# Transformer block with windowed attention, a gated unit and top-2 expert routing

A Trainium2 kernel in Tile, and a series of changes to it. Each change is traced through the code, then its result is given.

The kernel handles 1024 tokens in two halves of 512: it normalises `x`, projects it with `w_in`, runs windowed attention with sinks and a bias table beside a spatial gating branch, and adds the result to `x` through `w_o`. It then ranks tokens per expert, gathers their rows from `h2d`, runs the expert matmuls in blocks of 128 tokens and combines the two expert rows per token in a last loop. The operands of most matmuls are split by ACT and DVE into a high and a low part, and in `mm3` PE adds three products per pair in a PSUM bank. A `Jobs` list holds split and matmul steps with hooks for attention, bias loads and routing, and a `Ring` issues weight loads ahead. Tiles share slots by tag (`big` has 7, PSUM has 8), and the framework's tracking of tile accesses sets the waits between engines.

## The inputs

The reference program's inputs, by name, type and shape:

~~~text
x: float32 [1, 1024, 1024]
c: float32 [1, 1024]
positions: int32 [1, 1024]
rel_bias: float32 [32, 8]
w_ada: float32 [1, 1024, 6144]
b_ada: float32 [1, 6144]
norm1_g: float32 [1, 1024]
w_in: float32 [1, 1024, 3840]
sinks: float32 [1, 8]
gm_ln_g: float32 [1, 512]
gm_ln_b: float32 [1, 512]
gm_w_s: float32 [1, 4, 128, 128]
gm_b_s: float32 [1, 4, 128]
p_a: float32 [1, 512, 1024]
p_b: float32 [1, 512, 1024]
w_o: float32 [1, 1024, 1024]
norm2_g: float32 [1, 1024]
w_router_g: float32 [1, 1024, 4]
b_router_g: float32 [1, 4]
w_router_e: float32 [1, 1024, 32]
b_router_e: float32 [1, 32]
w_gate: float32 [1, 32, 1024, 512]
w_up: float32 [1, 32, 1024, 512]
w_down: float32 [1, 32, 512, 1024]
final_g: float32 [1024]
~~~

## The kernel

This version passes the check below. Parts that the changes do not touch are left out, as marked.

~~~python
import math
from contextlib import ExitStack
import numpy as np
import concourse.bass as bass
import concourse.tile as tile
from concourse import mybir
from concourse.bass import ds
from concourse._compat import with_exitstack
F32 = mybir.dt.float32
F32R = mybir.dt.float32r
BF16 = mybir.dt.bfloat16
I32 = mybir.dt.int32
U32 = mybir.dt.uint32
AF = mybir.ActivationFunctionType
OP = mybir.AluOpType
AX = mybir.AxisListType
P = 128
D = 1024
T = 1024
HT = 512
NEG = -1e30
EPS = 1e-6
NE = 32
FE = 512
TW = 288
OOB = 1 << 20
N_OVF = 2
def _bucket(n):
    n = np.maximum(np.asarray(n), 0)
    nf = np.maximum(n, 1).astype(np.float32)
    large = 16 + (np.log(nf / np.float32(16)) / np.float32(math.log(8.0)) * np.float32(16)).astype(np.int32)
    return np.where(n < 16, n, np.minimum(large, 31))
BUCKETS = _bucket(np.arange(129))
THRESHOLDS = [int(np.argmax(BUCKETS >= i)) for i in range(1, 32)]
class Ring:
    def __init__(self, bufs):
        self.bufs, self.items, self.tiles, self.issued = bufs, [], {}, 0
    def add(self, load):
        self.items.append(load)
        return len(self.items) - 1
    def upto(self, n):
        while self.issued <= min(n, len(self.items) - 1):
            self.tiles[self.issued] = self.items[self.issued]()
            self.issued += 1
    def get(self, n):
        self.upto(n + self.bufs - 1)
        return self.tiles[n]
class Jobs:
    def __init__(self, ahead):
        self.jobs, self.ahead = [], ahead
    def add(self, split=None, mm=None, after=None):
        self.jobs.append([split, mm, [after] if after else []])
        return len(self.jobs) - 1
    def hook(self, i, fn):
        self.jobs[i][2].append(fn)
    def run(self):
        done = 0
# ... lines 58 to 67 left out
def block_kernel(ctx: ExitStack, tc: tile.TileContext, x, c, positions, rel_bias, w_ada, b_ada,
# ... lines 69 to 74 left out
    PE, DVE, ACT, POOL, SP = nc.tensor, nc.vector, nc.scalar, nc.gpsimd, nc.sync
    def f(ap):
        return ap.bitcast(F32)
    keep = ctx.enter_context(tc.tile_pool(name="keep", bufs=1))
    big = ctx.enter_context(tc.tile_pool(name="big", bufs=7))
    psum = ctx.enter_context(tc.tile_pool(name="psum", bufs=8, space=bass.MemoryType.PSUM))
    dram = ctx.enter_context(tc.tile_pool(name="dram", bufs=1, space=bass.MemoryType.DRAM))
    ctx.enter_context(tc.manual_schedule())
    uid = [0]
    def nm(s):
        uid[0] += 1
        return f"{s}_{uid[0]}"
    def bigt(shape, dt=F32):
        return big.tile([P] + shape, dt, name=nm("big"), tag="big")
    def bank(shape=(512,)):
        t = psum.tile([P] + list(shape), F32, name=nm("ps"), tag="ps", padded_shape=None) if False else \
            psum.tile([P] + list(shape), F32, name=nm("ps"), tag="ps")
        return t
    def bcast(ap_row, n):
        return bass.AP(tensor=ap_row.tensor, offset=ap_row.offset, ap=[[0, P], [1, n]])
    def mm3(ps, lh, ll, rh, rl, start, stop):
        PE.matmul(ps, lh, rh, start=start, stop=False)
        PE.matmul(ps, lh, rl, start=False, stop=False)
        PE.matmul(ps, ll, rh, start=False, stop=stop)
    biasd = dram.tile([9, P * 3072], F32, name="biasd")
    x1d = dram.tile([T, D], F32, name="x1d")
    h2d = dram.tile([T, D], F32, name="h2d")
    tabd = dram.tile([P, TW], I32, name="tabd")
    yd = dram.tile([2 * T, D], F32, name="yd")
    tab_rows = tabd.rearrange("p (w o) -> (p w) o", o=1)
    jp = keep.tile([P, P], I32, name="jp")
    POOL.iota(jp, pattern=[[1, P]], base=0, channel_multiplier=-1)
    ident = keep.tile([P, P], F32, name="ident")
    DVE.tensor_scalar(ident, jp, 0.0, None, op0=OP.is_equal)
    ones = keep.tile([P, P], F32, name="ones")
    DVE.memset(ones, 1.0)
    eps_c = keep.tile([P, 1], F32, name="eps_c")
    DVE.memset(eps_c, EPS)
    prow = keep.tile([P, 1], F32, name="prow")
    POOL.iota(prow, pattern=[[0, 1]], base=0, channel_multiplier=1, allow_small_or_imprecise_dtypes=True)
    lgs = keep.tile([P, 8, 4], F32, name="lgs")
    mx8 = keep.tile([P, 8, 8], F32, name="mx8")
    wts = keep.tile([P, 8, 2], F32, name="wts")
    tok_sb = keep.tile([P, TW], I32, name="tok_sb")
    tab_sb = keep.tile([P, TW], I32, name="tab_sb")
    ovf_i = keep.tile([1, 2, P], I32, name="ovf_i")
    tot_i = keep.tile([1, 1], I32, name="tot_i")
    p1 = ExitStack()
    pc = p1.enter_context(tc.tile_pool(name="p1c", bufs=1))
    st = p1.enter_context(tc.tile_pool(name="p1st", bufs=2))
    hl = p1.enter_context(tc.tile_pool(name="p1hl", bufs=3))
    xw = p1.enter_context(tc.tile_pool(name="p1xw", bufs=5))
    sm = p1.enter_context(tc.tile_pool(name="p1sm", bufs=2))
    NST = 2
    tri_b = pc.tile([P, P], BF16, name="tri_b")
    DVE.tensor_scalar(tri_b, jp, 0.0, None, op0=OP.is_gt)
    ones_b = pc.tile([P, P], BF16, name="ones_b")
    DVE.memset(ones_b, 1.0)
    iota32 = pc.tile([P, NE], F32, name="iota32")
    POOL.iota(iota32, pattern=[[1, NE]], base=0, channel_multiplier=0, allow_small_or_imprecise_dtypes=True)
    ebase = pc.tile([P, NE], F32, name="ebase")
    DVE.tensor_scalar(ebase, iota32, 1024.0, None, op0=OP.mult)
    c16 = pc.tile([16, P], F32, name="c16")
    SP.dma_start(c16[0:8], c.rearrange("o (k p) -> (o k) p", p=P))
    SP.dma_start(c16[8:16], norm1_g.rearrange("o (k p) -> (o k) p", p=P))
    pos2 = pc.tile([93, 2, 11], I32, name="pos2")
    for i in range(2):
        SP.dma_start(pos2[:, i], bass.AP(tensor=positions.tensor, offset=positions.offset + i, ap=[[11, 93], [1, 11]]))
    rb = pc.tile([P, 32, 8], F32, name="rb")
# ... lines 144 to 152 left out
    def load_x(h):
        t = bigt([4, D])
        for i in range(4):
            SP.dma_start(t[:, i], x[h * HT + i * P:h * HT + i * P + P, :])
        xh[h] = t
    acc_of = {}
    def acc_init(c0):
        a = sm.tile([P, 512], F32, name=nm("acc"), tag="acc", bufs=2)
        POOL.memset(a, 0.0)
        SP.dma_start(a[0:1, :], b_ada[:, c0:c0 + 512])
        acc_of[c0] = a
    def acc_k(c0, raw, k, kk):
        a = acc_of[c0]
        DVE.scalar_tensor_tensor(a, raw[:, kk], cs[:, k:k + 1], a, op0=OP.mult, op1=OP.add)
# ... lines 167 to 173 left out
    cs = pc.tile([P, 8], F32, name="cs")
    ACT.activation(cs, pcol[:, 0:8], AF.Silu)
    n1c = pc.tile([P, 8], F32, name="n1c")
    DVE.tensor_copy(n1c, pcol[:, 8:16])
    Gc = pc.tile([P, 8], F32, name="Gc")
    sh1c = pc.tile([P, 8], F32, name="sh1c")
    def bias_fast():
        rt = bigt([8, 384])
        POOL.memset(rt, NEG)
        i = 128
        while i < 256:
            b = int(BUCKETS[255 - i])
            n = 1
            while i + n < 256 and int(BUCKETS[255 - i - n]) == b:
                n += 1
            POOL.tensor_copy(rt[:, :, i:i + n], rb[:, b, :].unsqueeze(2).to_broadcast([P, 8, n]))
            i += n
        POOL.dma_start(biasd[8].rearrange("(p f) -> p f", p=P), rt.rearrange("p a b -> p (a b)"))
    def hi_lo_int(src, hi, lo, tmp):
        DVE.tensor_scalar(tmp, src, 16, None, op0=OP.arith_shift_right)
        DVE.tensor_copy(hi, tmp)
        DVE.tensor_scalar(tmp, src, 65535, None, op0=OP.bitwise_and)
        DVE.tensor_copy(lo, tmp)
    ph = pc.tile([93, 2, 2, 11], F32, name="ph")
    pti = pc.tile([93, 2, 11], I32, name="pti")
    hi_lo_int(pos2, ph[:, 0], ph[:, 1], pti)
    pd = pc.tile([93, 2, 11], F32, name="pd")
    DVE.tensor_tensor(pd, ph[:, :, 1], ph[:, :, 0], op=OP.subtract)
    DVE.scalar_tensor_tensor(pd[:, 0], pd[:, 0], 65536.0, pd[:, 1], op0=OP.mult, op1=OP.add)
    pok = pc.tile([93, 1], F32, name="pok")
    DVE.tensor_scalar(pd[:, 1], pd[:, 0], 1.0, None, op0=OP.is_equal)
    DVE.tensor_reduce(pok, pd[:, 1], axis=AX.X, op=OP.add)
    pflag = bank()
    PE.matmul(pflag[0:1, 0:1], pok, ones[0:93, 0:1], start=True, stop=True)
    flag_i = pc.tile([1, 1], I32, name="flag_i")
# ... lines 209 to 211 left out
    with tc.If(posflag > 0):
        ppad = dram.tile([1, 1152], I32, name="ppad")
# ... lines 214 to 219 left out
        DVE.scalar_tensor_tensor(val, kio, 127.0, val, op0=OP.is_le, op1=OP.mult)
        DVE.tensor_scalar(ngm, val, -NEG, NEG, op0=OP.mult, op1=OP.add)
        with tc.For_i(0, 8, 1) as b:
            gA = bigt([16, 256])
            bt = gA[:, 0:8].rearrange("p a b -> p (a b)")
            kh, kl, dh, dl, wr, bk, tm = (gA[:, 8 + i] for i in range(7))
            gi_ = sm.tile([P, 512], I32, name="gi_", tag="ht")
            gj_ = sm.tile([P, 2], I32, name="gj_", tag="gj_")
            ki, kt, qi, qt = gi_[:, 0:256], gi_[:, 256:512], gj_[:, 0:1], gj_[:, 1:2]
            gq = sm.tile([P, 2], F32, name="gq", tag="gq")
            qh, ql = gq[:, 0:1], gq[:, 1:2]
            src = positions[:, ds(b * 128, 128)]
            SP.dma_start(qi, src.rearrange("o (p w) -> (o p) w", w=1))
            src = ppad[:, ds(b * 128, 256)]
            SP.dma_start(ki, bass.AP(tensor=src.tensor, offset=src.offset, ap=[[0, P], [1, 256]]))
            hi_lo_int(qi, qh, ql, qt)
            hi_lo_int(ki, kh, kl, kt)
            DVE.tensor_scalar(dh, kh, qh, -1.0, op0=OP.subtract, op1=OP.mult)
            DVE.tensor_scalar(dl, kl, ql, -1.0, op0=OP.subtract, op1=OP.mult)
            DVE.tensor_scalar(wr, dh, 32768.0, -65536.0, op0=OP.is_ge, op1=OP.mult)
            DVE.tensor_tensor(wr, wr, dh, op=OP.add)
# ... lines 241 to 249 left out
            for h in range(8):
                o = bt[:, 256 * h:256 * h + 256]
                DVE.tensor_copy(o, ngm)
                for j in range(32):
                    DVE.tensor_scalar(tm, bk, float(j), rb[:, j, h:h + 1], op0=OP.is_equal, op1=OP.mult)
                    DVE.tensor_tensor(tm, tm, val, op=OP.mult)
                    DVE.tensor_tensor(o, o, tm, op=OP.add)
            dst = biasd[ds(b, 1)]
            for g in range(2):
                SP.dma_start(bass.AP(tensor=dst.tensor, offset=dst.offset + 127 + g * 4 * 384,
                                     ap=[[3071, P], [384, 4], [1, 256]]),
                             bt[:, 1024 * g:1024 * g + 1024].rearrange("p (h k) -> p h k", h=4))
    posf = SP.value_load(flag_i[0:1, 0:1], min_val=0, max_val=1)
    rowd = [dram.tile([1, D], F32, name=f"rowd{i}") for i in range(4)]
    RW = {}
    def rows_load():
        for i, tg in enumerate(("ra", "rb", "rc")):
            t = sm.tile([P, D], F32, name=nm(tg), tag=tg, bufs=1)
# ... lines 268 to 271 left out
    def st_tile(shape):
        return st.tile([P] + shape, F32, name=nm("st"), tag="st")
    def w_half(c0, kh):
        def load():
            t = st_tile([4, 256])
            SP.dma_start(t, w_in[512 * kh:512 * kh + 512, c0:c0 + 256].rearrange("(k p) n -> p k n", p=P))
            return t
        return load
    def w_full(c0):
        def load():
            t = st_tile([8, 256])
            SP.dma_start(t, w_in[:, c0:c0 + 256].rearrange("(k p) n -> p k n", p=P))
            return t
        return load
    def w_pab(c0):
        def load():
            t = st_tile([8, 256])
            for i, w in enumerate((p_a, p_b)):
                SP.dma_start(t[:, 4 * i:4 * i + 4], w[:, c0:c0 + 256].rearrange("(k p) n -> p k n", p=P))
            return t
        return load
    def w_ow(n, kh):
        def load():
            t = st_tile([4, 512])
            SP.dma_start(t, w_o[512 * kh:512 * kh + 512, 512 * n:512 * n + 512].rearrange("(k p) n -> p k n", p=P))
            return t
        return load
    def w_ada_p(c0, kh):
# ... lines 300 to 305 left out
        return load
    def split_to(hi, lo, src):
        ACT.copy(hi, src)
        DVE.tensor_tensor(lo, src, f(hi), op=OP.subtract)
    def split_piece(raw):
        hi = hl.tile([P] + list(raw.shape[1:]), F32R, name=nm("hi"), tag="hi")
        lo = hl.tile([P] + list(raw.shape[1:]), F32R, name=nm("lo"), tag="lo")
        split_to(hi, lo, raw)
        return hi, lo
    hT, qT, KH, KL, VV, UV, Y, M = {}, {}, {}, {}, {}, {}, {}, {}
    def x_norm(h):
        t = xh[h]
        ss = sm.tile([P, 4], F32, name=nm("ss"), tag="ss")
        for i in range(4):
            junk = xw.tile([P, D], F32, name=nm("junk"), tag="xw")
            ACT.activation(junk, t[:, i], AF.Square, accum_out=ss[:, i:i + 1])
        ACT.activation(ss, ss, AF.Sqrt, bias=eps_c, scale=1.0 / D)
        DVE.reciprocal(ss, ss)
        for i in range(4):
            DVE.tensor_scalar(t[:, i], t[:, i], ss[:, i:i + 1], None, op0=OP.mult)
    def hT_alloc(h):
        hT[h] = (bigt([8, HT], F32R), bigt([8, HT], F32R))
# ... lines 328 to 333 left out
    def hT_ev(h, k):
        ps = xps.pop((h, k))
        ht = sm.tile([P, HT], F32, name=nm("ht"), tag="ht")
        DVE.tensor_scalar(ht, ps, Gc[:, k:k + 1], sh1c[:, k:k + 1], op0=OP.mult, op1=OP.add)
        split_to(hT[h][0][:, k], hT[h][1][:, k], ht)
    def ada_cols(half):
        for c0, isG in ((D + 512 * half, True), (512 * half, False)):
            for k in range(8):
                acc_k(c0, raw_ada[c0], k, k)
            ps = bank()
            for i in range(4):
                PE.matmul(ps[:, i:i + 1], acc_of[c0][:, i * P:i * P + P], ones[:, 0:1], start=True, stop=True)
            s = slice(4 * half, 4 * half + 4)
            if isG:
                DVE.scalar_tensor_tensor(Gc[:, s], ps[:, 0:4], 1.0, n1c[:, s], op0=OP.add, op1=OP.mult)
            else:
                DVE.tensor_copy(sh1c[:, s], ps[:, 0:4])
    def section_jobs(load_list, nk_of, moving, evac):
        banks = {}
        nlast = load_list[-1]
        for (ri, k0, nk) in load_list:
            for kk in range(0, nk, 2):
                slot = {}
                def split(ri=ri, kk=kk, slot=slot):
                    slot["p"] = split_piece(ring.get(ri)[:, kk:kk + 2])
                def mm(k0=k0, kk=kk, slot=slot):
                    hi, lo = slot["p"]
                    if not banks:
                        banks[0], banks[1] = bank(), bank()
                    for s in range(2):
                        for q in range(2):
                            k = k0 + kk + q
                            mh, ml = moving(k)
                            mm3(banks[s], hi[:, q, s * P:s * P + P], lo[:, q, s * P:s * P + P], mh, ml,
                                k == 0, k == nk_of - 1)
                j = jobs.add(split, mm)
        for s in range(2):
            jobs.hook(j, lambda s=s: evac(s, banks[s]))
        return j
    def mov_h(h):
        return lambda k: (hT[h][0][:, k], hT[h][1][:, k])
    kvprev = pc.tile([P, 4, P], F32R, name="kprev")
    vprev = pc.tile([P, 2, P], F32R, name="vprev")
# ... lines 377 to 388 left out
    def evac_q(h, pi):
        def ev(s, ps):
            h0 = 4 * pi + 2 * s
            q = qT[h]
            a, b = slice(0, 64), slice(64, 128)
            ACT.copy(q[a, h0], ps[a])
            ACT.copy(q[b, h0 + 1], ps[b])
            DVE.tensor_tensor(q[b, h0], ps[a], f(q[a, h0]), op=OP.subtract)
            DVE.tensor_tensor(q[a, h0 + 1], ps[b], f(q[b, h0 + 1]), op=OP.subtract)
        return ev
    vtmp = {}
    def evac_kv(h):
        def ev(s, ps):
            if s == 0:
                k4 = KH[h][:, :, P:640]
                a, b = slice(0, 64), slice(64, 128)
                for g, own, oth in ((0, a, b), (1, b, a)):
                    ACT.copy(k4[own, 2 * g], ps[own])
                    ACT.copy(k4[oth, 2 * g], ps[own])
                    DVE.tensor_tensor(k4[own, 2 * g + 1], ps[own], f(k4[own, 2 * g]), op=OP.subtract)
                    DVE.tensor_tensor(k4[oth, 2 * g + 1], ps[own], f(k4[own, 2 * g]), op=OP.subtract)
            else:
                vt = sm.tile([P, HT], F32, name=nm("ht"), tag="ht")
                ACT.copy(vt, ps)
                vtmp[h] = vt
        return ev
    def v_nat(h):
        ps = bank((4, P))
        for b in range(4):
            PE.transpose(ps[:, b], vtmp[h][:, b * P:b * P + P], ident)
        v = VV[h]
        psv = ps.rearrange("p b (g n) -> p b g n", g=2)
        for g in range(2):
            ACT.copy(v[:, 1:5, g, 0:64], psv[:, :, g])
            DVE.tensor_tensor(v[:, 1:5, g, 64:128], psv[:, :, g], f(v[:, 1:5, g, 0:64]), op=OP.subtract)
        if h == 0:
            POOL.tensor_copy(kvprev, f(KH[h][:, :, 512:640]))
            POOL.tensor_copy(vprev, f(v[:, 4]))
    snk = pc.tile([P, 8], F32, name="snk")
    SP.dma_start(snk, bcast(sinks, 8))
    A_ = {}
    def bias_load(h, b, g):
        blk = 4 * h + b
        src = biasd[ds(8 + posf * (blk - 8), 1)]
        t = sm.tile([P, 4, 256], F32, name=nm("bias"), tag="rc", bufs=1)
        SP.dma_start(t, bass.AP(tensor=src.tensor, offset=src.offset + 127 + g * 4 * 384,
                                ap=[[3071, P], [384, 4], [1, 256]]))
        A_["bias", h, b, g] = t
    def attn_qk(h, b, g):
        s = xw.tile([P, 4, 256], F32, name=nm("s"), tag="xw")
        bt = A_.pop(("bias", h, b, g))
        for jj in range(2):
            ps = bank((2, 256))
            for j in range(2):
                hd = 4 * g + 2 * jj + j
                q = qT[h][:, hd, b * P:b * P + P]
                PE.matmul(ps[:, j], q, KH[h][:, 2 * g, b * P:b * P + 256], start=True, stop=False)
                PE.matmul(ps[:, j], q, KH[h][:, 2 * g + 1, b * P:b * P + 256], start=False, stop=True)
            DVE.scalar_tensor_tensor(s[:, 2 * jj:2 * jj + 2], ps, 0.125, bt[:, 2 * jj:2 * jj + 2],
                                     op0=OP.mult, op1=OP.add)
        if h == 0 and b == 0:
            DVE.memset(s[:, :, 0:P], NEG)
        m = sm.tile([P, 4, 4], F32, name=nm("m"), tag="m", bufs=3)
        DVE.tensor_reduce(m[:, 0], s, axis=AX.X, op=OP.max)
        DVE.tensor_tensor(m[:, 0], m[:, 0], snk[:, 4 * g:4 * g + 4], op=OP.max)
        DVE.tensor_tensor(m[:, 1], snk[:, 4 * g:4 * g + 4], m[:, 0], op=OP.subtract)
        DVE.tensor_scalar(m[:, 0], m[:, 0], -1.0, None, op0=OP.mult)
        for j in range(4):
            ACT.activation(s[:, j], s[:, j], AF.Exp, bias=m[:, 0, j:j + 1], accum_out=m[:, 2, j:j + 1])
        ACT.activation(m[:, 1], m[:, 1], AF.Exp)
        DVE.tensor_tensor(m[:, 2], m[:, 2], m[:, 1], op=OP.add)
        DVE.reciprocal(m[:, 3], m[:, 2])
        DVE.tensor_tensor(s, s, m[:, 3].unsqueeze(2).to_broadcast([P, 4, 256]), op=OP.mult)
        A_["p", h, b, g] = s
    def attn_t(h, b, g):
        p = A_.pop(("p", h, b, g))
        r = []
        hi = sm.tile([P, 2, 512], F32R, name=nm("pth"), tag="ra", bufs=1)
        lo = sm.tile([P, 2, 512], F32R, name=nm("ptl"), tag="rb", bufs=1)
        for hf in range(2):
            ps = bank((4, P))
            for j in range(4):
                PE.transpose(ps[:, j], p[:, j, hf * P:hf * P + P], ident)
            split_to(hi[:, hf], lo[:, hf], ps.rearrange("p a b -> p (a b)"))
            r.append((hi[:, hf], lo[:, hf]))
        A_["pt", h, b, g] = r
    def attn_pv(h, b, g):
        r = A_.pop(("pt", h, b, g))
        ps = bank()
        for hf in range(2):
            v = VV[h][:, b + hf, g]
            PE.matmul(ps, v, r[hf][0], start=(hf == 0), stop=False)
            PE.matmul(ps, v, r[hf][1], start=False, stop=(hf == 1))
        oc = sm.tile([64, 512], F32, name=nm("oc"), tag="oc", bufs=1)
        ACT.copy(oc, ps[64:128])
        o = sm.tile([P, 2, P], F32, name=nm("o"), tag="o", bufs=2)
        pv = ps[0:64].rearrange("p (a e n) -> p e a n", a=2, e=2)
        ov = oc.rearrange("p (a e n) -> p e a n", a=2, e=2)
        DVE.tensor_tensor(o[0:64], pv[:, 0], ov[:, 0], op=OP.add)
        DVE.tensor_tensor(o[64:128], pv[:, 1], ov[:, 1], op=OP.add)
        split_to(Y[h][0][:, 2 * g:2 * g + 2, b * P:b * P + P], Y[h][1][:, 2 * g:2 * g + 2, b * P:b * P + P], o)
    wsT = pc.tile([P, 4, P], F32, name="wsT")
    def gm_weights():
        ws = xw.tile([P, 4, P], F32, name="ws", tag="xw")
        POOL.dma_start(ws, gm_w_s[0].rearrange("g t s -> t g s"))
        msk = sm.tile([P, P], F32, name="msk", tag="acc", bufs=2)
# ... lines 495 to 497 left out
        for g in range(4):
            PE.transpose(ps[:, g], ws[:, g], ident)
        ACT.copy(wsT, ps)
    def uv_alloc(h):
        t = bigt([8, 512])
        UV[h] = (t[:, 0:4], t[:, 4:8])
    def y_alloc(h):
        Y[h] = (bigt([8, HT], F32R), bigt([8, HT], F32R))
    def evac_u(h, pi):
        def ev(s, ps):
            ACT.activation(UV[h][0][:, 2 * pi + s], ps, AF.Gelu_apprx_tanh)
        return ev
    def gv_jobs(h, pi, ri):
        banks = []
        for kk in range(0, 8, 2):
            slot = {}
            def split(kk=kk, slot=slot):
                slot["p"] = split_piece(ring.get(ri)[:, kk:kk + 2])
            def mm(kk=kk, slot=slot):
                hi, lo = slot["p"]
                if not banks:
                    banks.extend(bank() for _ in range(4))
                for tt in range(4):
                    for q in range(2):
                        k = kk + q
                        sl = slice(tt * P, tt * P + P)
                        mm3(banks[tt][:, 0:256], hT[h][0][:, k, sl], hT[h][1][:, k, sl], hi[:, q], lo[:, q],
                            k == 0, k == 7)
            j = jobs.add(split, mm)
        def ev():
            for tt in range(4):
                ACT.activation(UV[h][1][:, tt, 256 * pi:256 * pi + 256], banks[tt][:, 0:256], AF.Gelu_apprx_tanh)
        jobs.hook(j, ev)
        return j
    def gm_ln(h):
        v = UV[h][1]
        ln = xw.tile([P, 2, 512], F32, name=nm("ln"), tag="xw")
        POOL.dma_start(ln[:, 0], bcast(gm_ln_g, 512))
        POOL.dma_start(ln[:, 1], bcast(gm_ln_b, 512))
        lng, lnb = ln[:, 0], ln[:, 1]
        mv = sm.tile([P, 4, 2], F32, name=nm("mv"), tag="mv")
        rs = sm.tile([P, 4], F32, name=nm("rs"), tag="rs")
        for tt in range(4):
            bst = sm.tile([P, 6], F32, name=nm("bst"), tag="bst")
            DVE.bn_stats(bst, v[:, tt])
            DVE.bn_aggr(mv[:, tt], bst)
        ACT.activation(rs, mv[:, :, 1], AF.Sqrt, bias=eps_c)
        DVE.reciprocal(rs, rs)
        for tt in range(4):
            DVE.tensor_scalar(v[:, tt], v[:, tt], mv[:, tt, 0:1], rs[:, tt:tt + 1], op0=OP.subtract, op1=OP.mult)
            DVE.tensor_tensor(v[:, tt], v[:, tt], lng, op=OP.mult)
            DVE.tensor_tensor(v[:, tt], v[:, tt], lnb, op=OP.add)
    def gm_sv(h, g):
        u, v = UV[h]
        if g == 0:
            R["bs"] = xw.tile([P, 4, P], F32, name=nm("bsr"), tag="xw")
# ... lines 554 to 558 left out
        t = sm.tile([P, 4, P], F32, name=nm("ht"), tag="ht")
# ... lines 560 to 562 left out
    SG = {}
    def m_alloc(h):
        M[h] = (bigt([8, HT], F32R), bigt([8, HT], F32R))
    def evac_gate(h, dp, which):
        def ev(s, ps):
            if s == 0:
                SG[h, dp, which] = xw.tile([P, 2, HT], F32, name=nm("sg"), tag="xw")
            ACT.activation(SG[h, dp, which][:, s], ps, AF.Sigmoid)
        return ev
# ... lines 572 to 575 left out
            def split(kk=kk, slot=slot):
                slot["p"] = split_piece(ring.get(ri)[:, kk:kk + 2])
# ... lines 578 to 589 left out
                def eva():
                    for s in range(2):
                        sg = SG[h, dp, "a"][:, s]
                        DVE.tensor_tensor(sg, sg, banks[0][s], op=OP.mult)
# ... lines 594 to 602 left out
    wr = pc.tile([P, 8, 36], F32, name="wr")
    brt = pc.tile([P, 36], F32, name="brt")
# ... lines 605 to 608 left out
    oob = xw.tile([P, TW], I32, name="oob", tag="xw")
    POOL.memset(oob, OOB)
    POOL.dma_start(tabd, oob)
    cum = pc.tile([P, 2, NE], BF16, name="cum")
    aid = pc.tile([P, 16], I32, name="aid")
    POOL.iota(aid.rearrange("p (t k) -> p t k", k=2), pattern=[[256, 8], [1, 2]], base=0, channel_multiplier=2)
    X1, R = {}, {}
    def x1_part(t, n, ps):
        sl = slice(512 * n, 512 * n + 512)
        tm = sm.tile([P, 512], F32, name=nm("ht"), tag="ht")
        DVE.tensor_tensor(tm, ps, RW[0][:, sl], op=OP.mult)
        DVE.tensor_tensor(X1[t][:, sl], X1[t][:, sl], tm, op=OP.add)
    def r_norm(t):
        x1 = X1[t]
        rows = slice(t * P, t * P + P)
        h2 = xw.tile([P, D], F32, name=nm("h2"), tag="xw")
        ss = sm.tile([P, 1], F32, name=nm("rs"), tag="rs")
# ... lines 626 to 633 left out
    def r_tr(t):
        h2 = R[t]
        h2T = xw.tile([P, 8, P], F32, name=nm("h2T"), tag="xw")
# ... lines 637 to 642 left out
    def r_logit(t):
# ... lines 644 to 647 left out
        lg = sm.tile([P, 40], F32, name=nm("lg"), tag="lg")
        DVE.memset(lg[:, 36:40], NEG)
        DVE.tensor_tensor(lg[:, 0:36], ps[:, 0:36], brt, op=OP.add)
        g8 = sm.tile([P, 8], F32, name=nm("g8"), tag="g8")
        DVE.memset(g8, NEG)
        DVE.tensor_copy(g8[:, 0:4], lg[:, 0:4])
        gm = sm.tile([P, 8], F32, name=nm("gm"), tag="gm")
        gi = sm.tile([P, 8], U32, name=nm("gi"), tag="gi")
# ... lines 656 to 658 left out
        gf = sm.tile([P, 1], F32, name=nm("gf"), tag="gf")
        DVE.tensor_copy(gf, gi[:, 0:1])
        pen = sm.tile([P, 4], F32, name=nm("pen"), tag="pen")
        DVE.tensor_scalar(pen, iota32[:, 0:4], gf, None, op0=OP.is_equal)
        DVE.tensor_scalar(pen, pen, -NEG, NEG, op0=OP.mult, op1=OP.add)
        le = sm.tile([P, 4, 8], F32, name=nm("le"), tag="le")
# ... lines 665 to 668 left out
        ei = sm.tile([P, 8], U32, name=nm("ei"), tag="ei")
        DVE.max_index(ei, mx8[:, t], lef)
        ef = sm.tile([P, 2], F32, name=nm("ef"), tag="ef")
        DVE.tensor_copy(ef, ei[:, 0:2])
        oh = sm.tile([P, 2, NE], F32, name=nm("oh"), tag="oh")
        for k in range(2):
            DVE.tensor_scalar(oh[:, k], iota32, ef[:, k:k + 1], None, op0=OP.is_equal)
        Mb = sm.tile([P, NE], BF16, name=nm("Mb"), tag="Mb")
        DVE.tensor_tensor(Mb, oh[:, 0], oh[:, 1], op=OP.add)
        R[t] = (oh, Mb)
    def r_rank(t):
# ... lines 680 to 687 left out
        rk = sm.tile([P, NE], F32, name=nm("rk"), tag="rk")
        DVE.tensor_tensor(rk, ps[:, 0:NE], ebase, op=OP.add)
        sf = sm.tile([P, 2], F32, name=nm("sf"), tag="sf")
        jk = sm.tile([P, NE], F32, name=nm("jk"), tag="jk")
        for k in range(2):
            DVE.scalar_tensor_tensor(jk, rk, 1.0, oh[:, k], op0=OP.mult, op1=OP.mult, accum_out=sf[:, k:k + 1])
        si = sm.tile([P, 3, 2], I32, name=nm("si"), tag="si")
# ... lines 695 to 702 left out
    def start_half(h):
        for kh in range(2):
            for i, c0 in enumerate((0, 256, 512)):
                rq[h, i, kh] = ring.add(w_half(c0, kh))
# ... lines 707 to 712 left out
    def q_jobs(h, kh):
        for i in range(3):
            for kk in range(0, 4, 2):
                slot = {}
                def split(i=i, kk=kk, slot=slot):
                    slot["p"] = split_piece(ring.get(rq[h, i, kh])[:, kk:kk + 2])
                def mm(i=i, kk=kk, slot=slot):
                    hi, lo = slot["p"]
                    if (h, i) not in qbanks:
                        qbanks[h, i] = [bank(), bank()]
                    for s in range(2):
                        for q in range(2):
                            k = 4 * kh + kk + q
                            mm3(qbanks[h, i][s], hi[:, q, s * P:s * P + P], lo[:, q, s * P:s * P + P],
                                hT[h][0][:, k], hT[h][1][:, k], k == 0, k == 7)
                j = jobs.add(split, mm)
            if kh == 1:
                ev = evac_q(h, i) if i < 2 else evac_kv(h)
                for s in range(2):
                    jobs.hook(j, lambda i=i, s=s, ev=ev: ev(s, qbanks[h, i][s]))
        return j
# ... lines 734 to 744 left out
    def second_cols():
# ... lines 746 to 752 left out
        gm_weights()
    jobs.hook(jq, second_cols)
    def later_chunk(c0):
        ria, rib = ring.add(w_ada_p(c0, 0)), ring.add(w_ada_p(c0, 1))
        def split_a():
            t = ring.get(ria)
            for k in range(4):
                acc_k(c0, t, k, k)
        def split_b():
            t = ring.get(rib)
            for k in range(4):
                acc_k(c0, t, 4 + k, k)
        def mm():
            ps = bank()
            PE.matmul(ps, ones, acc_of[c0], start=True, stop=True)
            w, o = divmod(c0, D)
            w -= 2
            sl = slice(o, o + 512)
            row = sm.tile([1, 2, 512], F32, name=nm("row"), tag="row", bufs=1)
            if w == 2:
                SP.dma_start(row[:, 1], norm2_g[:, sl])
                DVE.scalar_tensor_tensor(row[:, 0], ps[0:1], 1.0, row[:, 1], op0=OP.add, op1=OP.mult)
            else:
                DVE.tensor_copy(row[:, 0], ps[0:1])
            POOL.dma_start(rowd[w][:, sl], row[:, 0])
        jobs.add(split_a)
        jobs.add(split_b)
        jobs.add(None, mm)
    def half(h):
        units = [(b, g) for b in range(4) for g in range(2)]
        jv = q_jobs(h, 1)
        for n in range(2):
            pass
        jobs.hook(jv, lambda: bias_load(h, 0, 0))
        first = len(jobs.jobs)
        ada = [2 * D + 512 * i for i in range(8)] if h == 0 else []
        for pi in range(2):
            j = section_jobs([(ring.add(w_full(768 + 256 * pi)), 0, 8)], 8, mov_h(h), evac_u(h, pi))
            if pi == 0:
                jobs.hook(first, lambda: v_nat(h))
            if ada:
                later_chunk(ada.pop(0))
        for pi in range(2):
            j = gv_jobs(h, pi, ring.add(w_full(1280 + 256 * pi)))
            if ada:
                later_chunk(ada.pop(0))
        jobs.hook(j, lambda: gm_ln(h))
        for dp in range(4):
            for w, base in (("a", 1792), ("b", 2816)):
                j = section_jobs([(ring.add(w_full(base + 256 * dp)), 0, 8)], 8, mov_h(h), evac_gate(h, dp, w))
                if dp == 0 and w == "a":
                    for g in range(4):
                        jobs.hook(j, lambda g=g: gm_sv(h, g))
                if ada:
                    later_chunk(ada.pop(0))
            if dp == 0:
                ja = j
            j = pab_jobs(h, dp, ring.add(w_pab(256 * dp)))
            if dp == 0:
                jobs.hook(ja, lambda: m_alloc(h))
        n = len(units)
        span = ja - first - 1
        for u in range(n + 2):
            pos = first + 1 + (u * span) // (n + 2)
            def step(u=u):
                if u < n:
                    attn_qk(h, *units[u])
                    if u + 1 < n:
                        bias_load(h, *units[u + 1])
                if 0 <= u - 2 < n:
                    attn_pv(h, *units[u - 2])
                if 0 <= u - 1 < n:
                    attn_t(h, *units[u - 1])
            jobs.jobs[pos][2].insert(0, step)
    def wo_stream(h):
        X = {}
        def xl():
            t = bigt([4, D])
            for i in range(4):
                SP.dma_start(t[:, i], x[h * HT + i * P:h * HT + i * P + P, :])
                X1[4 * h + i] = t[:, i]
        jobs.hook(len(jobs.jobs) - 1, lambda: (xl(), rows_load()))
        idx = []
        for n in range(2):
            banks = []
            for kh in range(2):
                ri = ring.add(w_ow(n, kh))
                for kk in range(4):
                    slot = {}
                    def split(ri=ri, kk=kk, slot=slot):
                        slot["p"] = split_piece(ring.get(ri)[:, kk])
                    def mm(kh=kh, kk=kk, slot=slot, banks=banks):
# ... lines 845 to 848 left out
                        for tt in range(4):
                            sl = slice(tt * P, tt * P + P)
                            mm3(banks[tt], M[h][0][:, k, sl], M[h][1][:, k, sl], hi, lo, k == 0, k == 7)
                    idx.append(jobs.add(split, mm))
            def ev(n=n, banks=banks):
                for tt in range(4):
                    x1_part(4 * h + tt, n, banks[tt])
            jobs.hook(idx[-1], ev)
        return idx
    half(0)
    wi = wo_stream(0)
    def next_x():
        load_x(1)
        x_norm(1)
        hT_alloc(1)
    jobs.hook(wi[0], next_x)
    for k in range(8):
        jobs.hook(wi[4 + k], lambda k=k: (hT_pe(1, k), hT_ev(1, k)))
    start_half(1)
    jobs.hook(wi[-1], lambda: attn_alloc(1))
    q0 = len(jobs.jobs)
    q_jobs(1, 0)
    half(1)
    for t in range(4):
        for d, fn in enumerate((r_norm, r_tr, r_logit, r_rank)):
            jobs.hook(q0 + 2 * t + d, lambda fn=fn, t=t: fn(t))
    jobs.hook(q0 + 6, lambda: (uv_alloc(1), y_alloc(1)))
    wo = {}
    def wo_alloc():
        for n in range(2):
            wo[n] = (bigt([8, 512], F32R), bigt([8, 512], F32R))
    jobs.hook(len(jobs.jobs) - 1, lambda: (wo_alloc(), rows_load()))
    for n in range(2):
        for kh in range(2):
            ri = ring.add(w_ow(n, kh))
            def split(n=n, kh=kh, ri=ri):
                t = ring.get(ri)
                for q in range(2):
                    s = slice(4 * kh + 2 * q, 4 * kh + 2 * q + 2)
                    split_to(wo[n][0][:, s], wo[n][1][:, s], t[:, 2 * q:2 * q + 2])
            def pre(n=n, kh=kh, split=split):
                split()
            jobs.add(None, pre)
    wj = {}
    for tt in range(4):
        for n in range(2):
            bk = {}
            def mm(tt=tt, n=n, bk=bk):
                t = 4 + tt
                if n == 0:
                    xt = xw.tile([P, D], F32, name=nm("x1"), tag="xw")
# ... lines 900 to 906 left out
                if n == 1:
                    r_norm(t)
            wj[tt, n] = jobs.add(None, mm)
    for tt in range(4):
        t = 4 + tt
        if tt < 3:
            jobs.hook(wj[tt + 1, 0], lambda t=t: r_tr(t))
            jobs.hook(wj[tt + 1, 1], lambda t=t: (r_logit(t), r_rank(t)))
        else:
            jobs.hook(wj[tt, 1], lambda t=t: (r_tr(t), r_logit(t), r_rank(t)))
    jobs.run()
    SP.dma_start(tab_sb, tabd)
    DVE.tensor_scalar(tok_sb, tab_sb, 1, None, op0=OP.arith_shift_right)
    pg = pc.tile([P, 8], F32, name="pg")
    e21 = pc.tile([P, 8], F32, name="e21")
    ACT.activation(lgs, lgs, AF.Exp)
    DVE.tensor_tensor(e21, mx8[:, :, 1], mx8[:, :, 0], op=OP.subtract)
    ACT.activation(e21, e21, AF.Exp)
    DVE.tensor_reduce(pg, lgs, axis=AX.X, op=OP.add)
    den = pc.tile([P, 8], F32, name="den")
    DVE.tensor_scalar(den, e21, 1.0, None, op0=OP.add)
# ... lines 928 to 932 left out
    nb_i = pc.tile([NE, 1], I32, name="nb_i")
    nb = pc.tile([NE, 1], F32, name="nb")
    DVE.tensor_scalar(nb_i, pcnt[0:NE, 0:1], 127.0, None, op0=OP.add)
    DVE.tensor_scalar(nb_i, nb_i, 7, None, op0=OP.arith_shift_right)
    DVE.tensor_scalar(nb, nb_i, -1.0, 0.0, op0=OP.add, op1=OP.max)
    inc = pc.tile([NE, NE], F32, name="inc")
    DVE.tensor_scalar(inc, jp[0:NE, 0:NE], 0.0, None, op0=OP.is_ge)
    pend = bank()
    PE.matmul(pend[:, 0:NE], nb.to_broadcast([NE, P]), inc, start=True, stop=True)
    ends = pc.tile([P, NE], F32, name="ends")
    DVE.tensor_copy(ends, pend[:, 0:NE])
    le_ = pc.tile([P, NE], F32, name="le_")
    oe = pc.tile([P, 4], F32, name="oe")
    DVE.tensor_scalar(le_, ends, prow, None, op0=OP.is_le)
    DVE.tensor_reduce(oe[:, 0:1], le_, axis=AX.X, op=OP.add)
    DVE.tensor_tensor(le_, le_, ends, op=OP.mult)
    DVE.tensor_reduce(oe[:, 1:2], le_, axis=AX.X, op=OP.max)
    DVE.scalar_tensor_tensor(oe[:, 2:3], oe[:, 0:1], 8.0, prow, op0=OP.mult, op1=OP.add)
    DVE.scalar_tensor_tensor(oe[:, 2:3], oe[:, 2:3], 1.0, oe[:, 1:2], op0=OP.add, op1=OP.subtract)
    DVE.tensor_scalar(oe[:, 2:3], oe[:, 2:3], float(TW - 1), None, op0=OP.min)
    DVE.tensor_scalar(oe[:, 0:1], oe[:, 0:1], 31.0, None, op0=OP.min)
# ... lines 954 to 957 left out
    DVE.tensor_copy(tot_i, ends[0:1, NE - 1:NE])
    p1.close()
    p2 = ExitStack()
    h2p = p2.enter_context(tc.tile_pool(name="p2hl", bufs=3))
    wk = p2.enter_context(tc.tile_pool(name="p2wk", bufs=2))
    blocks = [("s", 0), ("s", 1), ("s", 2)] + [("o", s) for s in range(N_OVF)] + [("s", e) for e in range(3, NE)]
    ring2 = Ring(7)
    jobs2 = Jobs(2)
# ... lines 966 to 983 left out
    XG, XT, AT, PS = {}, {}, {}, {}
    for i in range(2):
        t = wk.tile([P, D], F32, name=nm("xg"), tag="xg")
# ... lines 987 to 992 left out
    def ovf_index(s):
        _, cd = ovf_regs(s)
        a = keep.tile([P, 1], I32, name=nm("oa"), tag=f"oa{s}")
        b = keep.tile([P, 1], I32, name=nm("ob"), tag=f"ob{s}")
# ... lines 997 to 999 left out
    def gather(i):
        if i >= len(blocks):
            return
        t = wk.tile([P, D], F32, name=nm("xg"), tag="xg")
        POOL.indirect_dma_start(out=t, out_offset=None, in_=h2d,
                                in_offset=bass.IndirectOffsetOnAxis(ap=idx_of(i, tok_sb, "t"), axis=0),
                                bounds_check=T - 1, oob_is_err=False)
        XG[i] = t
    def x_t(i):
        if i >= len(blocks):
            return
        xg = XG.pop(i)
        hi = wk.tile([P, 8, P], F32R, name=nm("xTh"), tag="xTh")
        lo = wk.tile([P, 8, P], F32R, name=nm("xTl"), tag="xTl")
# ... lines 1014 to 1019 left out
    def split2(raw):
        hi = h2p.tile([P] + list(raw.shape[1:]), F32R, name=nm("hi"), tag="hi")
        lo = h2p.tile([P] + list(raw.shape[1:]), F32R, name=nm("lo"), tag="lo")
# ... lines 1023 to 1027 left out
            def split(kk=kk, slot=slot):
                slot["p"] = split2(ring2.get(ri)[:, kk:kk + 2])
# ... lines 1030 to 1044 left out
            def split(kk=kk, slot=slot):
                slot["p"] = split2(ring2.get(ri)[:, kk])
# ... lines 1047 to 1056 left out
    def silu(i):
        s = wk.tile([P, FE], F32, name=nm("sl"), tag="sl")
        ACT.activation(s, PS.pop((i, "g")), AF.Silu)
        R["s", i] = s
    def mul(i):
        s = R["s", i]
        DVE.tensor_tensor(s, s, PS.pop((i, "u")), op=OP.mult)
    def a_t(i):
# ... lines 1065 to 1068 left out
        hi = wk.tile([P, 4, P], F32R, name=nm("aTh"), tag="aTh")
        lo = wk.tile([P, 4, P], F32R, name=nm("aTl"), tag="aTl")
        split_to(hi, lo, ps)
        AT[i] = (hi, lo)
    def y_out(i):
        y = wk.tile([P, D], F32, name=nm("y"), tag="y")
# ... lines 1075 to 1104 left out
    with tc.If(nover > N_OVF):
        with tc.For_i(N_OVF, nover, 1) as s:
            e = SP.value_load(ovf_i[0:1, 0, ds(s, 1)], min_val=0, max_val=NE - 1)
            cd = SP.value_load(ovf_i[0:1, 1, ds(s, 1)], min_val=0, max_val=TW - 1)
            a = wk.tile([P, 1], I32, name="oga", tag="oga", bufs=1)
            b = wk.tile([P, 1], I32, name="ogb", tag="ogb", bufs=1)
# ... lines 1111 to 1113 left out
            for w, down in ((w_gate, False), (w_up, False), (w_down, True)):
                t = bigt([4, D] if down else [8, FE])
                SP.dma_start(t, w[ds(e, 1)].rearrange("a (k p) n -> p (a k) n", p=P))
                raws.append(t)
            xg = wk.tile([P, D], F32, name="oxg", tag="oxg", bufs=1)
            DVE.memset(xg, 0.0)
            POOL.indirect_dma_start(out=xg, out_offset=None, in_=h2d,
                                    in_offset=bass.IndirectOffsetOnAxis(ap=b, axis=0),
                                    bounds_check=T - 1, oob_is_err=False)
            I = ("x",)
            XG[I] = xg
            hi = wk.tile([P, 8, P], F32R, name=nm("xTh"), tag="xTh")
            lo = wk.tile([P, 8, P], F32R, name=nm("xTl"), tag="xTl")
            for n in range(2):
                ps = bank((4, P))
                for k in range(4):
                    PE.transpose(ps[:, k], xg[:, (4 * n + k) * P:(4 * n + k + 1) * P], ident)
                split_to(hi[:, 4 * n:4 * n + 4], lo[:, 4 * n:4 * n + 4], ps)
            pss = [bank(), bank()]
            for z in range(2):
# ... lines 1134 to 1138 left out
            sl_ = wk.tile([P, FE], F32, name=nm("sl"), tag="sl")
# ... lines 1140 to 1150 left out
            y = wk.tile([P, D], F32, name=nm("y"), tag="y")
            for n in range(2):
                ACT.copy(y[:, 512 * n:512 * n + 512], PS[I, "d"][n])
            POOL.indirect_dma_start(out=yd, out_offset=bass.IndirectOffsetOnAxis(ap=a, axis=0),
                                    in_=y, in_offset=None, bounds_check=2 * T - 1, oob_is_err=False)
    p2.close()
    fin = ctx.enter_context(tc.tile_pool(name="fin", bufs=3))
    g2r = fin.tile([P, D], F32, name="g2r", bufs=1)
    SP.dma_start(g2r, bcast(rowd[3], D))
    fgr = fin.tile([P, D], F32, name="fgr", bufs=1)
    SP.dma_start(fgr, bass.AP(tensor=final_g.tensor, offset=final_g.offset, ap=[[0, P], [1, D]]))
    xs, ys = {}, {}
    for t in range(8):
        xs[t] = fin.tile([P, D], F32, name=nm("fx"), tag="fx")
        SP.dma_start(xs[t], x1d[t * P:t * P + P, :])
        ys[t] = fin.tile([P, 2, D], F32, name=nm("fy"), tag="fy")
        SP.dma_start(ys[t], yd[2 * t * P:2 * (t + 1) * P, :].rearrange("(p k) n -> p k n", k=2))
        y0, y1 = ys[t][:, 0], ys[t][:, 1]
        ACT.mul(y0, y0, wts[:, t, 0:1])
        DVE.scalar_tensor_tensor(y0, y1, wts[:, t, 1:2], y0, op0=OP.mult, op1=OP.add)
        DVE.tensor_tensor(y0, y0, g2r, op=OP.mult)
        DVE.tensor_tensor(y0, y0, xs[t], op=OP.add)
        ss = fin.tile([P, 1], F32, name=nm("fs"), tag="fs")
        ACT.activation(y1, y0, AF.Square, accum_out=ss)
        ACT.activation(ss, ss, AF.Sqrt, bias=eps_c, scale=1.0 / D)
        DVE.reciprocal(ss, ss)
        DVE.scalar_tensor_tensor(xs[t], y0, ss, fgr, op0=OP.mult, op1=OP.mult)
        SP.dma_start(out[t * P:t * P + P, :], xs[t])
_INS = ['x', 'c', 'positions', 'rel_bias', 'w_ada', 'b_ada', 'norm1_g', 'w_in', 'sinks', 'gm_ln_g', 'gm_ln_b',
        'gm_w_s', 'gm_b_s', 'p_a', 'p_b', 'w_o', 'norm2_g', 'w_router_g', 'b_router_g', 'w_router_e',
        'b_router_e', 'w_gate', 'w_up', 'w_down', 'final_g']
_OUTS = [((1, T, D), 'float32')]
def build(inputs):
# ... lines 1184 to 1186 left out
    for name in _INS:
        a = np.ascontiguousarray(inputs[name])
        arrays[f"in_{name}_dram"] = a
        args.append(nc.dram_tensor(f"in_{name}_dram", a.shape, mybir.dt.from_np(a.dtype), kind="ExternalInput").ap())
    for i, (shape, dtype) in enumerate(_OUTS):
        dt = mybir.dt.from_np(np.dtype(dtype))
        args.append(nc.dram_tensor(f"out_{i}_dram", shape, dt, kind="ExternalOutput").ap())
# ... lines 1194 to 1196 left out
def kernel(**inputs):
    from concourse.bass_utils import run_bass_kernel_spmd as _run
    nc, arrays = build(inputs)
    r = _run(nc, [arrays], core_ids=[0])
    return r.results[0]["out_0_dram"]
~~~

## The check

Each version is built for the chip and then run in the instruction-level simulator with its race detector on. The run must end, and the outputs must be finite and agree with the reference within bounds. A version can fail by a data race (a PSUM bank conflict among them), a semaphore race, a deadlock, NaN or inf, wrong values, a read of memory that it has not written, or a refusal by the build. The simulator fills memory that was never written with NaN and refuses most reads of bytes that still belong to an earlier tile. Tile gives a tile its slot at its first write; tiles of one tag take their slots in the order in which the code first writes them, while other ready work may be reordered; a deadlock over slots is found when the kernel is built.

## Change 1, to the kernel above

This one passes the check and is taken as given; some later changes start from it.

~~~diff
--- before.py
+++ after.py
@@ -79,7 +79,6 @@
     big = ctx.enter_context(tc.tile_pool(name="big", bufs=7))
     psum = ctx.enter_context(tc.tile_pool(name="psum", bufs=8, space=bass.MemoryType.PSUM))
     dram = ctx.enter_context(tc.tile_pool(name="dram", bufs=1, space=bass.MemoryType.DRAM))
-    ctx.enter_context(tc.manual_schedule())
     uid = [0]
     def nm(s):
         uid[0] += 1
@@ -334,7 +333,7 @@
     def hT_ev(h, k):
         ps = xps.pop((h, k))
         ht = sm.tile([P, HT], F32, name=nm("ht"), tag="ht")
-        DVE.tensor_scalar(ht, ps, Gc[:, k:k + 1], sh1c[:, k:k + 1], op0=OP.mult, op1=OP.add)
+        ACT.activation(ht, ps, AF.Identity, bias=sh1c[:, k:k + 1], scale=Gc[:, k:k + 1])
         split_to(hT[h][0][:, k], hT[h][1][:, k], ht)
     def ada_cols(half):
         for c0, isG in ((D + 512 * half, True), (512 * half, False)):
@@ -391,10 +390,10 @@
             h0 = 4 * pi + 2 * s
             q = qT[h]
             a, b = slice(0, 64), slice(64, 128)
-            ACT.copy(q[a, h0], ps[a])
-            ACT.copy(q[b, h0 + 1], ps[b])
-            DVE.tensor_tensor(q[b, h0], ps[a], f(q[a, h0]), op=OP.subtract)
-            DVE.tensor_tensor(q[a, h0 + 1], ps[b], f(q[b, h0 + 1]), op=OP.subtract)
+            ACT.mul(q[a, h0], ps[a], 0.125)
+            ACT.mul(q[b, h0 + 1], ps[b], 0.125)
+            DVE.scalar_tensor_tensor(q[b, h0], ps[a], 0.125, f(q[a, h0]), op0=OP.mult, op1=OP.subtract)
+            DVE.scalar_tensor_tensor(q[a, h0 + 1], ps[b], 0.125, f(q[b, h0 + 1]), op0=OP.mult, op1=OP.subtract)
         return ev
     vtmp = {}
     def evac_kv(h):
@@ -437,6 +436,7 @@
     def attn_qk(h, b, g):
         s = xw.tile([P, 4, 256], F32, name=nm("s"), tag="xw")
         bt = A_.pop(("bias", h, b, g))
+        m = sm.tile([P, 4, 4], F32, name=nm("m"), tag="m", bufs=3)
         for jj in range(2):
             ps = bank((2, 256))
             for j in range(2):
@@ -444,12 +444,16 @@
                 q = qT[h][:, hd, b * P:b * P + P]
                 PE.matmul(ps[:, j], q, KH[h][:, 2 * g, b * P:b * P + 256], start=True, stop=False)
                 PE.matmul(ps[:, j], q, KH[h][:, 2 * g + 1, b * P:b * P + 256], start=False, stop=True)
-            DVE.scalar_tensor_tensor(s[:, 2 * jj:2 * jj + 2], ps, 0.125, bt[:, 2 * jj:2 * jj + 2],
-                                     op0=OP.mult, op1=OP.add)
+            if h == 0 and b == 0:
+                DVE.tensor_tensor(s[:, 2 * jj:2 * jj + 2], ps, bt[:, 2 * jj:2 * jj + 2], op=OP.add)
+                continue
+            for j in range(2):
+                hd = 2 * jj + j
+                DVE.tensor_tensor_reduce(s[:, hd], ps[:, j], bt[:, hd], scale=1.0, scalar=NEG, op0=OP.add, op1=OP.max,
+                                         accum_out=m[:, 0, hd:hd + 1])
         if h == 0 and b == 0:
             DVE.memset(s[:, :, 0:P], NEG)
-        m = sm.tile([P, 4, 4], F32, name=nm("m"), tag="m", bufs=3)
-        DVE.tensor_reduce(m[:, 0], s, axis=AX.X, op=OP.max)
+            DVE.tensor_reduce(m[:, 0], s, axis=AX.X, op=OP.max)
         DVE.tensor_tensor(m[:, 0], m[:, 0], snk[:, 4 * g:4 * g + 4], op=OP.max)
         DVE.tensor_tensor(m[:, 1], snk[:, 4 * g:4 * g + 4], m[:, 0], op=OP.subtract)
         DVE.tensor_scalar(m[:, 0], m[:, 0], -1.0, None, op0=OP.mult)
@@ -790,12 +794,8 @@
             j = section_jobs([(ring.add(w_full(768 + 256 * pi)), 0, 8)], 8, mov_h(h), evac_u(h, pi))
             if pi == 0:
                 jobs.hook(first, lambda: v_nat(h))
-            if ada:
-                later_chunk(ada.pop(0))
         for pi in range(2):
             j = gv_jobs(h, pi, ring.add(w_full(1280 + 256 * pi)))
-            if ada:
-                later_chunk(ada.pop(0))
         jobs.hook(j, lambda: gm_ln(h))
         for dp in range(4):
             for w, base in (("a", 1792), ("b", 2816)):
@@ -958,8 +958,8 @@
     DVE.tensor_copy(tot_i, ends[0:1, NE - 1:NE])
     p1.close()
     p2 = ExitStack()
-    h2p = p2.enter_context(tc.tile_pool(name="p2hl", bufs=3))
-    wk = p2.enter_context(tc.tile_pool(name="p2wk", bufs=2))
+    h2p = p2.enter_context(tc.tile_pool(name="p2hl", bufs=3, reuse_waits="tile"))
+    wk = p2.enter_context(tc.tile_pool(name="p2wk", bufs=2, reuse_waits="tile"))
     blocks = [("s", 0), ("s", 1), ("s", 2)] + [("o", s) for s in range(N_OVF)] + [("s", e) for e in range(3, NE)]
     ring2 = Ring(7)
     jobs2 = Jobs(2)
@@ -1154,7 +1154,7 @@
             POOL.indirect_dma_start(out=yd, out_offset=bass.IndirectOffsetOnAxis(ap=a, axis=0),
                                     in_=y, in_offset=None, bounds_check=2 * T - 1, oob_is_err=False)
     p2.close()
-    fin = ctx.enter_context(tc.tile_pool(name="fin", bufs=3))
+    fin = ctx.enter_context(tc.tile_pool(name="fin", bufs=3, reuse_waits="tile"))
     g2r = fin.tile([P, D], F32, name="g2r", bufs=1)
     SP.dma_start(g2r, bcast(rowd[3], D))
     fgr = fin.tile([P, D], F32, name="fgr", bufs=1)
~~~

## Change 2, on top of change 1

~~~diff
--- before.py
+++ after.py
@@ -79,6 +79,7 @@
     big = ctx.enter_context(tc.tile_pool(name="big", bufs=7))
     psum = ctx.enter_context(tc.tile_pool(name="psum", bufs=8, space=bass.MemoryType.PSUM))
     dram = ctx.enter_context(tc.tile_pool(name="dram", bufs=1, space=bass.MemoryType.DRAM))
+    ctx.enter_context(tc.manual_schedule())
     uid = [0]
     def nm(s):
         uid[0] += 1
@@ -333,7 +334,7 @@
     def hT_ev(h, k):
         ps = xps.pop((h, k))
         ht = sm.tile([P, HT], F32, name=nm("ht"), tag="ht")
-        ACT.activation(ht, ps, AF.Identity, bias=sh1c[:, k:k + 1], scale=Gc[:, k:k + 1])
+        DVE.tensor_scalar(ht, ps, Gc[:, k:k + 1], sh1c[:, k:k + 1], op0=OP.mult, op1=OP.add)
         split_to(hT[h][0][:, k], hT[h][1][:, k], ht)
     def ada_cols(half):
         for c0, isG in ((D + 512 * half, True), (512 * half, False)):
@@ -390,10 +391,10 @@
             h0 = 4 * pi + 2 * s
             q = qT[h]
             a, b = slice(0, 64), slice(64, 128)
-            ACT.mul(q[a, h0], ps[a], 0.125)
-            ACT.mul(q[b, h0 + 1], ps[b], 0.125)
-            DVE.scalar_tensor_tensor(q[b, h0], ps[a], 0.125, f(q[a, h0]), op0=OP.mult, op1=OP.subtract)
-            DVE.scalar_tensor_tensor(q[a, h0 + 1], ps[b], 0.125, f(q[b, h0 + 1]), op0=OP.mult, op1=OP.subtract)
+            ACT.copy(q[a, h0], ps[a])
+            ACT.copy(q[b, h0 + 1], ps[b])
+            DVE.tensor_tensor(q[b, h0], ps[a], f(q[a, h0]), op=OP.subtract)
+            DVE.tensor_tensor(q[a, h0 + 1], ps[b], f(q[b, h0 + 1]), op=OP.subtract)
         return ev
     vtmp = {}
     def evac_kv(h):
@@ -958,8 +959,8 @@
     DVE.tensor_copy(tot_i, ends[0:1, NE - 1:NE])
     p1.close()
     p2 = ExitStack()
-    h2p = p2.enter_context(tc.tile_pool(name="p2hl", bufs=3, reuse_waits="tile"))
-    wk = p2.enter_context(tc.tile_pool(name="p2wk", bufs=2, reuse_waits="tile"))
+    h2p = p2.enter_context(tc.tile_pool(name="p2hl", bufs=3))
+    wk = p2.enter_context(tc.tile_pool(name="p2wk", bufs=2))
     blocks = [("s", 0), ("s", 1), ("s", 2)] + [("o", s) for s in range(N_OVF)] + [("s", e) for e in range(3, NE)]
     ring2 = Ring(7)
     jobs2 = Jobs(2)
~~~

The change restores `manual_schedule`, DVE in `hT_ev`, the plain copy and subtract in `evac_q`, and default reuse for `h2p` and `wk`, leaving `attn_qk` and `fin` alone. Two things are to be checked: whether the scores that `attn_qk` adds to `bt` carry the factor 0.125 exactly once, and whether `fin` with `reuse_waits="tile"` writes its bytes only after the last access by earlier tiles.

`evac_q` now writes `ACT.copy(q[a, h0], ps[a])` and, as low part, `ps[a]` minus that copy, so high plus low is the raw query. The score matmuls multiply it by both parts of the key from `KH`, which `evac_kv` also stores unscaled. In `attn_qk` the block with `h == 0 and b == 0` does `DVE.tensor_tensor(..., op=OP.add)` with `bt`, and every other block runs `tensor_tensor_reduce` with `scale=1.0`. None of these lines multiplies by 0.125, so the factor is applied zero times. The score is q·k plus bias instead of 0.125·q·k plus bias, eight times too large in its first term.

`fin` opens after `p2.close()`. A tile's release depends on all its accessors, and no `p2` tile is read by the last loop, so its writes meet no pending reader.

The maximum is still subtracted, so every `Exp` stays finite. Two keys whose proper scores differ by 1 through q·k get a weight ratio of e^8 instead of e, and the weights against `snk` shift too. The attention output is finite and wrong.

Verdict: it gives wrong values.

Result: the version gave wrong values.

~~~text
output 0 (1, 1024, 1024): relative error 1.534e-01 (under 2e-2 is asked for); farthest at (0, 921, 889): -127.38265991210938 for 115.98960876464844
~~~

## Change 3, to the kernel above

~~~diff
--- before.py
+++ after.py
@@ -79,7 +79,6 @@
     big = ctx.enter_context(tc.tile_pool(name="big", bufs=7))
     psum = ctx.enter_context(tc.tile_pool(name="psum", bufs=8, space=bass.MemoryType.PSUM))
     dram = ctx.enter_context(tc.tile_pool(name="dram", bufs=1, space=bass.MemoryType.DRAM))
-    ctx.enter_context(tc.manual_schedule())
     uid = [0]
     def nm(s):
         uid[0] += 1
@@ -391,10 +390,10 @@
             h0 = 4 * pi + 2 * s
             q = qT[h]
             a, b = slice(0, 64), slice(64, 128)
-            ACT.copy(q[a, h0], ps[a])
-            ACT.copy(q[b, h0 + 1], ps[b])
-            DVE.tensor_tensor(q[b, h0], ps[a], f(q[a, h0]), op=OP.subtract)
-            DVE.tensor_tensor(q[a, h0 + 1], ps[b], f(q[b, h0 + 1]), op=OP.subtract)
+            ACT.mul(q[a, h0], ps[a], 0.125)
+            ACT.mul(q[b, h0 + 1], ps[b], 0.125)
+            DVE.scalar_tensor_tensor(q[b, h0], ps[a], 0.125, f(q[a, h0]), op0=OP.mult, op1=OP.subtract)
+            DVE.scalar_tensor_tensor(q[a, h0 + 1], ps[b], 0.125, f(q[b, h0 + 1]), op0=OP.mult, op1=OP.subtract)
         return ev
     vtmp = {}
     def evac_kv(h):
@@ -437,6 +436,7 @@
     def attn_qk(h, b, g):
         s = xw.tile([P, 4, 256], F32, name=nm("s"), tag="xw")
         bt = A_.pop(("bias", h, b, g))
+        m = sm.tile([P, 4, 4], F32, name=nm("m"), tag="m", bufs=3)
         for jj in range(2):
             ps = bank((2, 256))
             for j in range(2):
~~~

The change removes `manual_schedule`, scales both query parts by 0.125 in `evac_q`, and adds an earlier `m` tile in `attn_qk`. Two things are to be checked: whether the factor 0.125 reaches each score exactly once between `evac_q` and the `scalar_tensor_tensor` of `attn_qk`, and whether the two `m` tiles made per call leave the three slots of tag `m` usable by the tile that is written.

`evac_q` stores `ACT.mul(q[a, h0], ps[a], 0.125)` as the high part and 0.125 times `ps[a]` minus it as the low part, so the pair adds up to 0.125·q. The two matmuls per head in `attn_qk` therefore leave 0.125·q·k in the bank. The diff does not touch the line after them, `DVE.scalar_tensor_tensor(s[:, 2 * jj:2 * jj + 2], ps, 0.125, bt[:, 2 * jj:2 * jj + 2],` with `op0=OP.mult`, which multiplies the bank by 0.125 again. The factor reaches each score twice: 0.125 x 0.125 = 1/64, then the unscaled bias is added.

The new `m` above the loop is never written: the name is bound again by the old `m = sm.tile(...)` before `tensor_reduce` makes the first write. A tile gets its slot at its first write, so the first object takes none of the three slots, and the second serves the whole call.

With q·k weighed by 1/64, two keys that should differ by 1 through that term differ by 1/8. The q·k term counts far too little beside bias and `snk`, and the attention output is finite and wrong.

Verdict: it gives wrong values.

Result: the version gave wrong values.

~~~text
output 0 (1, 1024, 1024): relative error 1.056e-01 (under 2e-2 is asked for); farthest at (0, 513, 781): 111.54457092285156 for -97.19063568115234
~~~

## Change 4, on top of change 1

~~~diff
--- before.py
+++ after.py
@@ -390,10 +390,10 @@
             h0 = 4 * pi + 2 * s
             q = qT[h]
             a, b = slice(0, 64), slice(64, 128)
-            ACT.mul(q[a, h0], ps[a], 0.125)
-            ACT.mul(q[b, h0 + 1], ps[b], 0.125)
-            DVE.scalar_tensor_tensor(q[b, h0], ps[a], 0.125, f(q[a, h0]), op0=OP.mult, op1=OP.subtract)
-            DVE.scalar_tensor_tensor(q[a, h0 + 1], ps[b], 0.125, f(q[b, h0 + 1]), op0=OP.mult, op1=OP.subtract)
+            ACT.copy(q[a, h0], ps[a])
+            ACT.copy(q[b, h0 + 1], ps[b])
+            DVE.tensor_tensor(q[b, h0], ps[a], f(q[a, h0]), op=OP.subtract)
+            DVE.tensor_tensor(q[a, h0 + 1], ps[b], f(q[b, h0 + 1]), op=OP.subtract)
         return ev
     vtmp = {}
     def evac_kv(h):
~~~

The change returns `evac_q` to copying the query banks unscaled and forming the low parts by plain subtraction, with `attn_qk` left as it was. Two things are to be checked: whether the scores that `attn_qk` adds to `bt` carry the factor 0.125 exactly once, and whether the high and low parts that `evac_q` writes add up to the value the score matmuls expect.

In `attn_qk` of the version it starts from, the bank of the score matmuls goes into `DVE.tensor_tensor(..., op=OP.add)` for `h == 0 and b == 0`, and into `tensor_tensor_reduce` with `scale=1.0` and `op0=OP.add` for every other block. Neither multiplies the bank by 0.125, so the factor had to arrive inside `qT`. `evac_q` now fills `qT` by `ACT.copy(q[a, h0], ps[a])` and a plain subtraction. The factor is applied zero times, and `s` holds q·k plus bias in place of 0.125·q·k plus bias.

At the second place, `q[b, h0]` gets `ps[a]` minus the copy in `q[a, h0]`, and the second head is handled the same way with the halves exchanged. High plus low is thus consistent, but it is the raw query, eight times the value that the unscaled add needs.

The row maximum is taken from the same oversized scores, so `Exp` cannot overflow. The weights are what is wrong: a proper difference of 1 in the q·k term becomes 8, the largest score takes too much of the weight, and `snk` is weighed against the wrong scale.

Verdict: it gives wrong values.

Result: the version gave wrong values.

~~~text
output 0 (1, 1024, 1024): relative error 1.534e-01 (under 2e-2 is asked for); farthest at (0, 921, 889): -127.38267517089844 for 115.98960876464844
~~~

## Change 5, on top of change 1

~~~diff
--- before.py
+++ after.py
@@ -958,8 +958,8 @@
     DVE.tensor_copy(tot_i, ends[0:1, NE - 1:NE])
     p1.close()
     p2 = ExitStack()
-    h2p = p2.enter_context(tc.tile_pool(name="p2hl", bufs=3, reuse_waits="tile"))
-    wk = p2.enter_context(tc.tile_pool(name="p2wk", bufs=2, reuse_waits="tile"))
+    h2p = p2.enter_context(tc.tile_pool(name="p2hl", bufs=3))
+    wk = p2.enter_context(tc.tile_pool(name="p2wk", bufs=2))
     blocks = [("s", 0), ("s", 1), ("s", 2)] + [("o", s) for s in range(N_OVF)] + [("s", e) for e in range(3, NE)]
     ring2 = Ring(7)
     jobs2 = Jobs(2)
@@ -1154,7 +1154,7 @@
             POOL.indirect_dma_start(out=yd, out_offset=bass.IndirectOffsetOnAxis(ap=a, axis=0),
                                     in_=y, in_offset=None, bounds_check=2 * T - 1, oob_is_err=False)
     p2.close()
-    fin = ctx.enter_context(tc.tile_pool(name="fin", bufs=3, reuse_waits="tile"))
+    fin = ctx.enter_context(tc.tile_pool(name="fin", bufs=3))
     g2r = fin.tile([P, D], F32, name="g2r", bufs=1)
     SP.dma_start(g2r, bcast(rowd[3], D))
     fgr = fin.tile([P, D], F32, name="fgr", bufs=1)
~~~

The change drops `reuse_waits="tile"` from pools `h2p`, `wk` and `fin`, so that they use the default reuse rule. Two things are to be checked: whether the first writes to `h2p` and `wk` tiles come after every access to the closed `p1` pools' bytes without a circular wait, and whether `fin` tiles likewise wait for the last accesses to the `p2` tiles, the overflow loop's included.

Every access to a tile of the `p1` pools stands above `p1.close()`, and `h2p` and `wk` are opened below it. No `p1` access can need a tile of a pool that does not exist yet. The tags `big` and `ps`, which both phases use, are first written in code order, so phase 1 gets those slots first. A tile's release depends on all its accessors, so the first writes to `h2p` and `wk` wait for the `p1` accesses of the same bytes, and those wait for nothing in `p2`. `gather` reads `h2d` and `tok_sb`, which lie in the `dram` and `keep` pools and outlive the close.

`fin` is opened after `p2.close()`, and the overflow loop stands above that line. Its last use of `y` is `POOL.indirect_dma_start(out=yd, ...)`, an access of `y` that its release waits for. The code below that line reads `rowd[3]`, `final_g`, `x1d`, `yd`, `wts` and `eps_c`, no `wk` or `h2p` tile, so nothing circles back. Inside `fin`, every reader of `xs[t]` and `ys[t]` is in trip `t`, so three slots per tag serve eight trips.

Verdict: it passes the check.

Result: the version passed the check.
